# A change to a kernel

A Trainium2 kernel in raw Bass. Each change is traced through the code before it is run; then its result is given, and at the end why.

## The inputs

From the reference program:

~~~python
D_MODEL = 1024
BATCH = 1
SEQ = 512
DEPTH = 1
DEC_BATCH = 8
DEC_SEQ = 4
PAST_LEN = 512
PAGE_SIZE = 128
ATTN_W = D_MODEL // 2
POOL_W = D_MODEL - ATTN_W
HEAD_DIM = 64
QK_HEAD = 2 * HEAD_DIM
VAL_DIM = 2 * HEAD_DIM
N_HEADS = ATTN_W // VAL_DIM
QK_W = N_HEADS * QK_HEAD
POOL_WINDOWS = (2, 4, 8, 16)
N_POOL_GROUPS = len(POOL_WINDOWS)
POOL_GROUP_W = POOL_W // N_POOL_GROUPS
POOL_BUF = max(POOL_WINDOWS) - 1
IN_W = POOL_W + 2 * QK_W + N_HEADS * VAL_DIM
MIX_W = POOL_W + N_HEADS * VAL_DIM
N_EXPERTS = 32
TOP_K = 4
D_FF = D_MODEL
SWIGLU_LIMIT = 7.0
SWIGLU_ALPHA = 1.702
EXPERT_BLOCK = 128
Q_BLOCK = 128
RMS_EPS = 1e-6
NEG_INF = -1e30
kernel_name = 'hymba_pool_diffattn_moe_step'
_drawn_inputs = setup_inputs
def setup_inputs(seed: int = 0) -> dict:
    key = jax.random.key(seed)
    ks = jax.random.split(key, 26)
    f32 = jnp.float32
    n_pages = PAST_LEN // PAGE_SIZE
    n_used = DEC_BATCH * n_pages
    n_phys = n_used + max(1, n_used // 4)
    def nrm(k, shape, s):
        return jax.random.normal(k, shape, f32) * s
    page_table = jax.random.permutation(ks[5], n_phys)[:n_used].reshape(DEC_BATCH, n_pages).astype(jnp.int32)
    return {
        'x_prompt': nrm(ks[0], (BATCH, SEQ, D_MODEL), 1.0),
        'x_sample': nrm(ks[1], (DEC_BATCH, DEC_SEQ, D_MODEL), 1.0),
        'state_pool': nrm(ks[2], (DEPTH, DEC_BATCH, POOL_BUF, POOL_W), 1.0),
        'cache_k': nrm(ks[3], (DEPTH, n_phys, PAGE_SIZE, N_HEADS, QK_HEAD), 1.0),
        'cache_v': nrm(ks[4], (DEPTH, n_phys, PAGE_SIZE, N_HEADS, VAL_DIM), 1.0),
        'page_table': page_table,
        'norm1_g': 1.0 + nrm(ks[6], (DEPTH, D_MODEL), 0.02),
        'w_in': nrm(ks[7], (DEPTH, D_MODEL, IN_W), D_MODEL ** -0.5),
        'pool_w': nrm(ks[8], (DEPTH, N_POOL_GROUPS, POOL_GROUP_W, POOL_GROUP_W), POOL_GROUP_W ** -0.5),
        'pool_scale': 1.0 + nrm(ks[9], (DEPTH, POOL_W), 0.1),
        'lambda_q1': nrm(ks[10], (DEPTH, HEAD_DIM), 0.1),
        'lambda_k1': nrm(ks[11], (DEPTH, HEAD_DIM), 0.1),
        'lambda_q2': nrm(ks[12], (DEPTH, HEAD_DIM), 0.1),
        'lambda_k2': nrm(ks[13], (DEPTH, HEAD_DIM), 0.1),
        'subln_g': 1.0 + nrm(ks[14], (DEPTH, VAL_DIM), 0.02),
        'w_out': nrm(ks[15], (DEPTH, MIX_W, D_MODEL), MIX_W ** -0.5),
        'norm2_g': 1.0 + nrm(ks[16], (DEPTH, D_MODEL), 0.02),
        'router_w': nrm(ks[17], (DEPTH, D_MODEL, N_EXPERTS), D_MODEL ** -0.5),
        'router_b': nrm(ks[18], (DEPTH, N_EXPERTS), 0.01),
        'w1': nrm(ks[19], (DEPTH, N_EXPERTS, D_MODEL, 2 * D_FF), D_MODEL ** -0.5),
        'b1': nrm(ks[20], (DEPTH, N_EXPERTS, 2 * D_FF), 0.01),
        'w2': nrm(ks[21], (DEPTH, N_EXPERTS, D_FF, D_MODEL), D_FF ** -0.5),
        'b2': nrm(ks[22], (DEPTH, N_EXPERTS, D_MODEL), 0.01),
        'normf_g': 1.0 + nrm(ks[23], (D_MODEL,), 0.02),
    }
def setup_inputs(seed=0):
    import zlib
    import numpy as np
    out = dict(_drawn_inputs(seed))
    spreads = {}
    factors = {'lambda_q1': 3.948, 'b1': 8.0, 'b2': 8.0, 'normf_g': 2.903}
    for name, (base, spread) in spreads.items():
        noise = np.random.default_rng([zlib.crc32(name.encode()), seed]).standard_normal(out[name].shape)
        drawn = base * np.exp(spread * noise) if base else spread * noise
        out[name] = jnp.asarray(drawn.astype(out[name].dtype))
    for name, factor in factors.items():
        out[name] = (out[name] * factor).astype(out[name].dtype)
    return out
~~~

## The kernel

This version passes the check below. Parts that the changes do not touch are left out, as marked.

~~~python
# ... lines 1 to 3 stand in the diff
from concourse import mybir
ALU = mybir.AluOpType
ACT = mybir.ActivationFunctionType
F32 = mybir.dt.float32
F32R = mybir.dt.float32r
I32 = mybir.dt.int32
U32 = mybir.dt.uint32
AX = mybir.AxisListType.X
P = 128
D = 1024
SEQ = 512
NB = 8
# ... lines 16 to 22 left out
PAGES = 4
POOLW = 512
BUF = 15
NE = 32
TOPK = 4
KT = D // P
# ... lines 29 to 35 stand in the diff
RAW, RING = 4, 4
CH = 2048
W1C, W2C = 8, 4
PER = W1C + W2C
PRO = 12
# ... lines 41 to 49 left out
A_ACT, A_G, A_SIG, A_L, A_Y, A_TMP = 7168, 8192, 9216, 10240, 11264, 12288
# ... lines 51 to 53 left out
ARENA = 13312
# ... lines 55 to 60 left out
C_EPS = C_EYE + NE
# ... lines 62 to 111 left out
def build(nc, a):
# ... lines 113 to 116 left out
    h2_dram = nc.dram_tensor("h2_rows", [NTOK, D], F32).ap()
    y_dram = nc.dram_tensor("expert_rows", [NTOK * TOPK, D], F32).ap()
    with ExitStack() as ctx:
        def sb(name, shape, dt=F32):
            return ctx.enter_context(nc.sbuf_tensor(name, shape, dt))
        def sem(name):
            return ctx.enter_context(nc.semaphore(name))
# ... lines 124 to 128 left out
        ar = sb("arena", [P, ARENA])
        bias_r = sb("bias_r", [2 * NE, 3 * D], F32R)
# ... lines 131 to 133 left out
        st = sb("stats", [P, 64])
# ... lines 135 to 150 left out
        ps = ctx.enter_context(nc.psum_tensor("ps", [P, 8, 512], F32))
        def A(at, *shape):
            n = int(np.prod(shape))
            v = ar[:, at:at + n]
            if len(shape) == 2:
                v = v.rearrange("p (a b) -> p a b", a=shape[0])
            if len(shape) == 3:
                v = v.rearrange("p (a b c) -> p a b c", a=shape[0], b=shape[1])
            return v
        ident = cst[:, C_ID:C_ID + P]
        lamv, gsub = A(A_LAM, 4 * HD), A(A_GSUB, P)
        slots = A(6784, P)
        rbias, lgt, sel, oh4, kv4 = A(A_RT, NE), A(A_RT + 32, NE), A(A_RT + 64, NT, NE), A(A_RT + 224, 4, NE), A(A_RT + 352, 4, NE)
        before = A(A_CUM, NT + 1, NE)
        tri, ones = A(A_TRI, P), A(A_TRI + P, P)
        iota = cst[:, C_IOTA:C_IOTA + 640]
        v_nat, q_t, k_t = A(A_V, NT, 512), A(A_QT, H, NTOK), A(A_KT, H, NTOK)
        dist, dist_s = A(A_DIST, 512), A(A_DIST + 512, 576)
        k_nat, u_smp = A(A_KN, NT, 512), A(A_US, 512)
        u_nat = raw[:, 3, :].rearrange("p (t n) -> p t n", t=4)
        band = A(A_BAND, 4, 3, P)
        sband = A(A_BAND + 1536, 4, 2, 32)
        x_buf = raw[:, 1, :].rearrange("p (a n) -> p a n", a=2)
        xn, g1 = [raw[:, 2, 0:D], A(A_XN, D)], raw[:, 2, D:2 * D]
# ... lines 175 to 177 left out
        kt_s, q_blk = raw[:, 3, 0:1024].rearrange("p (a n) -> p a n", a=2), raw[:, 3, 1024:2048].rearrange("p (a n) -> p a n", a=32)
        pr = A(A_P, 4, 512)
        aa, at_sb = A(A_A, 2, 512), A(A_AT, 2, 512)
        o_nat, o_sq = A(A_ON, 512), A(A_SQ, 512)
# ... lines 182 to 188 stand in the diff
        eps = cst[:, C_EPS:C_EPS + 1]
        choices = [A(A_XG, 4 * D), A(A_XG + 4 * D, 4 * D)]
        choices += [y[:, i:i + 2, :].rearrange("p s n -> p (s n)").bitcast(F32) for y, i in ((hi, 0), (hi, 2), (lo, 0))]
        def y_fin(t):
            return raw[:, t // 2, D * (t % 2):D * (t % 2) + D]
        def sample_cols(y, t):
            return y[:, 4:8, 512 + 16 * t:528 + 16 * t].rearrange("p h (b q) -> p h b q", q=NS)
        def every_32(src):
            return src.rearrange("p h (b x) -> p h b x", x=32)[:, :, :, 0:NS]
# ... lines 198 to 201 left out
        s_x = [sem(f"x_loaded{i}") for i in range(2)]
        s_cst = sem("constants_loaded")
        s_g1 = sem("g1_loaded")
        s_late = sem("pool_inputs_loaded")
        s_raw = [sem(f"raw_loaded{i}") for i in range(RAW)]
        s_hi, s_lo = sem("hi_done"), sem("lo_done")
        s_pad, s_ss, s_rt, s_xn, s_tp = sem("pads_zeroed"), sem("squares_summed"), sem("root_done"), sem("xn_done"), sem("xn_transposed")
        s_th, s_tl = sem("xt_hi_done"), sem("xt_lo_done")
        s_dve, s_act_c, s_pool_c = sem("dve_chain"), sem("act_chain"), sem("pool_chain")
        s_bh, s_lam, s_lame = sem("bias_rounded"), sem("lambda_dots"), sem("lambda_exps")
        s_z, s_ze = sem("z_unit_done"), sem("z_unit_out")
        s_kt, s_kte = sem("k_transposed"), sem("kt_out")
        s_d, s_de, s_po, s_ph, s_pl = sem("pool_diff"), sem("pool_diff_out"), sem("pool_lin"), sem("pool_hi"), sem("pool_lo")
        s_sc, s_sb, s_mx, s_e = sem("scores_done"), sem("scores_biased"), sem("max_done"), sem("exp_done")
        s_a, s_atr, s_ate, s_pv = sem("weights_done"), sem("weights_transposed"), sem("weights_t_out"), sem("pv_done")
        s_oc = sem("o_copied")
        s_os, s_or, s_on, s_ot, s_oh_, s_ol = (sem(n) for n in ("o_squares", "o_root", "o_normed", "o_transposed", "o_hi", "o_lo"))
        s_pg = [sem(f"pages_loaded{i}") for i in range(3)]
        s_qb, s_kp, s_kc, s_sss = sem("q_blocks"), sem("pages_used"), sem("page_t_out"), sem("sample_scores")
        s_smx, s_se, s_sa, s_ptr, s_pe = (sem(n) for n in ("sample_max", "sample_exp", "sample_weights", "sample_wt", "sample_wt_out"))
        s_xr, s_w, s_he = [sem(f"x_reloaded{i}") for i in range(3)], sem("w_out_unit"), sem("h_unit")
        s_n2, s_r2, s_h2, s_h2d, s_h2t, s_h2e, s_lg, s_lge = (sem(n) for n in ("n2_squares", "n2_root", "h2_done", "h2_stored", "h2_transposed", "h2t_out", "router_done", "logits_out"))
        s_gm, s_ge, s_sel, s_rk, s_tab = sem("gate_max"), sem("gate_exp"), sem("selected"), sem("ranks"), sem("tables_done")
        s_cum = sem("selections_summed")
        s_pcz = sem("p_columns_zeroed")
        s_late2 = sem("router_inputs_loaded")
        s_ohd, s_ix, s_ixe, s_gat = sem("onehot_done"), sem("index_product"), sem("index_out"), sem("rows_gathered")
# ... lines 229 to 235 stand in the diff
        s_gf, s_fs, s_fr, s_fo = sem("gf_loaded"), sem("final_squares"), sem("final_root"), sem("final_done")
        s_out, s_outp, s_ust = sem("outputs_stored"), sem("caches_stored"), sem("u_stored")
        s_fd = sem("final_done_on_vector")
        s_fc, s_fk, s_fn = sem("final_reciprocal"), sem("gated_sum_chain"), sem("final_normalised")
        s_carry = sem("carries_waits")
        block = ctx.enter_context(nc.Block())
        def first(m):
            return PRO + W1C + PER * (m - 1)
        def second(m):
            return PRO + W1C + PER * m + W1C
        EXTRA = PRO + PER * NE
        assert EXTRA % RAW == 0 and EXTRA % RING == 0 and PRO % RAW == 0
        def slot_count(g, off):
            return g * 2, off
        class Chunks:
# ... lines 251 to 256 left out
            def number(self, j):
                return self.step * PER + (self.base + j)
            def loaded(self, j):
                before = PRO if self.raw_slot(j) == 0 else 0
                return self.step * (16 * PER // RAW) + 16 * (before + (self.base + j - PRO) // RAW + 1)
# ... lines 262 to 274 left out
        def _(sp):
            def load_x(t):
                src, r = x_in[t]
# ... lines 278 to 280 left out
                sp.dma_start(x_buf[0:n, t % 2, :], src[r:r + n, :]).then_inc(s_x[t % 2], 16)
            def load_pro(g):
                if g:
                    sp.wait_ge(s_lo, g)
                src = w_in[:, :, 256 * g:256 * g + 256] if g < 8 else w_out[:, :, 256 * (g - 8):256 * (g - 8) + 256]
                sp.dma_start(raw[:, 0, :].rearrange("p (k n) -> p k n", k=KT), src).then_inc(s_raw[0], 16)
            load_x(0)
            sp.dma_start(g1, a["norm1_g"].to_broadcast([P, D])).then_inc(s_g1, 16)
# ... lines 289 to 295 left out
            for half in range(2):
                rows = slice(NE * half, NE * half + NE)
                sp.dma_start(ar[rows, 0:2 * D], a["b1"][0]).then_inc(s_cst, 16)
                sp.dma_start(ar[rows, 2 * D:3 * D], a["b2"][0]).then_inc(s_cst, 16)
            for i, n in enumerate(("lambda_q1", "lambda_k1", "lambda_q2", "lambda_k2")):
                sp.dma_start(lamv[:, i * HD:(i + 1) * HD], a[n].to_broadcast([P, HD])).then_inc(s_cst, 16)
            sp.dma_start(gsub, a["subln_g"].to_broadcast([P, P])).then_inc(s_cst, 16)
            with nc.allow_non_contiguous_dma("512 words"):
                sp.dma_start(psc[:], a["pool_scale"][0].rearrange("(g p) -> p g", p=P)).then_inc(s_cst, 16)
            sp.dma_start(pt[:], a["page_table"].rearrange("b n -> (b n)").rearrange("(a n) -> a n", a=1)).then_inc(s_cst, 16)
            sp.dma_start(ar[:, A_DIST:A_DIST + 1088], a["c_dist"]).then_inc(s_cst, 16)
            sp.dma_start(ar[:, A_BAND:A_BAND + 1792], a["c_band"]).then_inc(s_cst, 16)
# ... lines 308 to 311 left out
            for g in range(3, PRO):
                load_pro(g)
            sp.wait_ge(s_cst, 16 * 13)
            number = [sp.value_load(pt[0:1, i:i + 1], min_val=0, max_val=a["cache_k"].shape[1] - 1) for i in range(NB * PAGES)]
            def load_pages(cache, b, s):
                if s == 0:
                    sp.wait_ge(s_lo, PRO)
# ... lines 319 to 322 left out
                for n in range(PAGES):
                    sp.dma_start(page[:, PAGES * (s % 3) + n, :],
                                 a[cache][0][bass.ds(number[b * PAGES + n], 1)].rearrange("a t h d -> (a t) (h d)")).then_inc(s_pg[s % 3], 16)
# ... lines 326 to 329 left out
            def load_expert(ck, j, e, k, second_half):
                if second_half:
                    src = a["w2"][0][bass.ds(e, 1), 256 * k:256 * k + 256, :].rearrange("a (k p) n -> p (a k) n", p=P)
                    dst = raw[:, ck.raw_slot(j), :].rearrange("p (k n) -> p k n", k=2)
                else:
                    src = a["w1"][0][bass.ds(e, 1), P * k:P * k + P, :].rearrange("a p n -> (a p) n")
                    dst = raw[:, ck.raw_slot(j), :]
                return sp.dma_start(dst, src).then_inc(s_raw[ck.raw_slot(j)], 16)
            start = Chunks(PRO, 0)
            for j in range(W1C):
# ... lines 340 to 346 left out
                if j >= RAW:
                    sp.wait_ge(s_lo, PRO + j - RAW + 1)
                load_expert(start, j, 0, j, False)
            def body_loads(n):
                ck = Chunks(PRO + W1C, n)
                for j in range(PER):
                    sp.wait_ge(s_lo, ck.number(j) - RAW + 1)
                    if j < W1C:
                        load_expert(ck, j, n + 1, j, False)
                    else:
                        load_expert(ck, j, n, j - W1C, True)
# ... lines 358 to 360 left out
            tail = Chunks(PRO + W1C + PER * (NE - 1), 0)
            for j in range(W2C):
                sp.wait_ge(s_lo, tail.number(j) - RAW + 1)
                load_expert(tail, j, NE - 1, j, True)
            sp.wait_ge(s_tab, 3)
            def further(e, r, i):
                ck = Chunks(EXTRA, i)
                for j in range(PER):
                    sp.wait_ge(s_lo, ck.number(j) - RAW + 1)
                    load_expert(ck, j, e, j % W1C, j >= W1C)
# ... lines 371 to 373 left out
            sp.wait_ge(s_pc, PER * NE)
            sp.wait_ge(s_gat, 16 * (NE + 2))
            sp.wait_ge(s_sca, 16 * NE)
            sp.dma_start(raw[:, 3, 0:D], a["normf_g"].rearrange("(a n) -> a n", a=1).to_broadcast([P, D])).then_inc(s_gf, 16)
# ... lines 378 to 392 left out
        @block.gpsimd
        def _(pool):
            pool.memset(t_hi[:, :, NTOK:640].bitcast(F32), 0.0)
            pool.memset(t_lo[:, :, NTOK:640].bitcast(F32), 0.0)
# ... lines 397 to 402 stand in the diff
            pool.dma_start(a["new_pool_sample"][0, :, 0:BUF - NS, :], a["state_pool"][0, :, NS:BUF, :]).then_inc(s_outp, 16)
            def store(nat, prompt, sample):
                pool.dma_start(a[prompt][0, 0].rearrange("(t p) h d -> p t (h d)", p=P), nat[:, 0:4, :]).then_inc(s_outp, 16)
                pool.dma_start(a[sample][0].rearrange("b t h d -> (b t) (h d)"), nat[0:32, 4, :]).then_inc(s_outp, 16)
# ... lines 407 to 418 left out
            def reload_x(t, signal):
                src, r = x_in[t]
                n = TILES[t][1]
                pool.dma_start(h_res[0:n, SLOT_H[t], :], src[r:r + n, :]).then_inc(signal, 16)
# ... lines 423 to 428 left out
            pool.dma_start(g2, a["norm2_g"].to_broadcast([P, D])).then_inc(s_late2, 16)
            pool.dma_start(rbias, a["router_b"].to_broadcast([P, NE])).then_inc(s_late2, 16)
            pool.dma_start(ar[:, A_TRI:A_TRI + 2 * P], a["c_tri"]).then_inc(s_late2, 16)
# ... lines 432 to 442 left out
            def alone():
                pool.sem_inc(s_carry, 1)
            def make_onehot(m, column, rows, chain):
                if not isinstance(m, int) or m > 0:
                    pool.wait_ge(s_ix, m)
                alone()
# ... lines 449 to 451 left out
                if isinstance(m, int) and m == 0:
                    return
                alone()
# ... lines 455 to 457 left out
            def gather(m, column, chain, before):
                pool.wait_ge(s_ixe, m + 1)
                if not isinstance(m, int) or m > 0:
                    pool.wait_ge(s_xt, before)
                    pool.wait_ge(s_gat, m * 16)
                alone()
                pool.tensor_copy(idx_g[:], idx[:, bass.ds(column, 1), 0]).then_inc(s_pool_c, 1)
                pool.wait_ge(s_pool_c, chain + 3)
                alone()
# ... lines 467 to 483 stand in the diff
                alone()
                pool.tensor_copy(idx_s[:], idx[:, bass.ds(column, 1), 1]).then_inc(s_pool_c, 1)
                pool.wait_ge(s_pool_c, chain + 1)
                pool.wait_ge(s_ye, m + 1)
                alone()
                pool.indirect_dma_start(out=y_dram, out_offset=bass.IndirectOffsetOnAxis(ap=idx_s[:, 0:1], axis=0),
                                        in_=y_sb, in_offset=None,
                                        bounds_check=NTOK * TOPK - 1, oob_is_err=False).then_inc(s_sca, 16)
            for m in range(3):
# ... lines 493 to 512 stand in the diff
                chain = i * 5 + (4 * NE + 8)
                pool.wait_ge(s_ix, i + (NE + 2))
                alone()
# ... lines 516 to 523 stand in the diff
            further_blocks(pool, further)
            pool.wait_ge(s_gf, 16)
            for p, t in enumerate(FINAL[0:3]):
                n = TILES[t][1]
                pool.wait_ge(s_fn, p + 1)
                pool.tensor_tensor(y_fin(t)[0:n, :], y_fin(t)[0:n, :], raw[0:n, 3, 0:D], ALU.mult).then_inc(s_fo, 1)
        @block.scalar
        def _(act_e):
# ... lines 532 to 542 left out
            def norm1_sums(t):
# ... lines 544 to 547 left out
                act_e.activation(st[0:n, 8 + t:9 + t], st[0:n, 2 + t:3 + t], ACT.Sqrt, scale=1.0 / D, bias=eps[0:n]).then_inc(s_rt, 1)
            act_e.wait_ge(s_g1, 32)
            norm1_sums(0)
            for t, (_, n) in enumerate(TILES):
                if t + 1 < NT:
                    norm1_sums(t + 1)
                act_e.wait_ge(s_tp, t + 1)
                if t == 0:
                    act_e.wait_ge(s_pad, 1)
                src = ps[:, 2 * (t % 2):2 * (t % 2) + 2, :].rearrange("p b (k c) -> p (b k) c", c=P)[:, :, 0:n]
                act_e.activation(t_hi[:, :, P * t:P * t + n], src, ACT.Copy).then_inc(s_th, 1)
# ... lines 559 to 565 stand in the diff
                act_e.activation(st[:, 16:18], st[:, 14:16], ACT.Exp).then_inc(s_lame, 1)
                act_e.wait_ge(s_bh, 2)
            for i, (c, kind, t, part) in enumerate(UNITS):
                if i in (1, 3):
                    pro_hi(2 + i // 2)
# ... lines 571 to 576 left out
                if kind == "q":
                    h = 2 * (c - 2) + t
                    n = NTOK // 2
                    act_e.activation(q_t[:, h, n * part:n * part + n], ps[:, bank, 0:n], ACT.Copy, scale=HD ** -0.5).then_inc(s_ze, 1)
# ... lines 581 to 594 left out
            def pool_hi(g):
                act_e.wait_ge(s_po, g + 1)
                b = 4 + 2 * (g % 2)
                act_e.activation(t_hi[:, g, 0:512], ps[:, b, :], ACT.Copy, scale=psc[:, g:g + 1])
                act_e.activation(t_hi[:, g, 512:544], ps[:, b + 1, 0:32], ACT.Copy, scale=psc[:, g:g + 1]).then_inc(s_ph, 1)
# ... lines 600 to 605 left out
            def o_root(i, n):
                act_e.wait_ge(s_os, i + 1)
                act_e.activation(st[0:n, 28:32], st[0:n, 28:32], ACT.Sqrt, scale=1.0 / P, bias=eps[0:n]).then_inc(s_or, 1)
            def o_hi(i):
                act_e.wait_ge(s_ot, i + 1)
                src = ps[:, 7, :].rearrange("p (h c) -> p h c", c=P)
                if i < 4:
                    act_e.activation(t_hi[:, 4:8, P * i:P * i + P], src, ACT.Copy).then_inc(s_oh_, 1)
                else:
                    act_e.activation(sample_cols(t_hi, i - 4), every_32(src), ACT.Copy).then_inc(s_oh_, 1)
# ... lines 616 to 651 left out
            start = Chunks(PRO, 0)
            def norm2_sums(t):
# ... lines 654 to 657 left out
                act_e.activation(st[0:n, 36 + t:37 + t], st[0:n, 36 + t:37 + t], ACT.Sqrt, scale=1.0 / D, bias=eps[0:n]).then_inc(s_r2, 1)
            def h2_out(t):
# ... lines 660 to 663 left out
                src = ps[:, 0:2, :].rearrange("p b (k c) -> p (b k) c", c=P)[:, :, 0:n]
                act_e.activation(h2_t[:, t % 2, :].rearrange("p (k c) -> p k c", c=P)[:, :, 0:n], src, ACT.Copy).then_inc(s_h2e, 1)
# ... lines 666 to 678 left out
            act_e.activation(st[:, 60:61], eps, ACT.Sqrt)
            norm2_sums(4)
            act_e.activation(st[:, 61:62], eps, ACT.Exp)
# ... lines 682 to 686 left out
            def expert_hi(ck, j):
                act_e.wait_ge(s_pc, ck.number(j) - PRO - RING + 1)
                split_hi(ck.raw_slot(j), ck.slot(j), ck.loaded(j))
            def rows_hi(m, src_sem, done, dst):
                act_e.wait_ge(src_sem, m + 1)
                src = ps[:, 6:8, :].rearrange("p b (k c) -> p (b k) c", c=P)
# ... lines 693 to 704 stand in the diff
                    act_e.wait_ge(s_sca, m * 16)
                act_e.activation(y_sb, ps[:, 4:6, :].rearrange("p b n -> p (b n)"), ACT.Copy).then_inc(s_ye, 1)
            act_e.wait_ge(s_w, 20)
            for j in range(RING):
# ... lines 709 to 724 stand in the diff
                for j in range(j0, before_act):
                    expert_hi(ck, j)
                    if j == 2:
                        y_out(n - 1, ck.number(0) - PRO)
# ... lines 729 to 740 stand in the diff
            tail = Chunks(PRO + W1C + PER * (NE - 1), 0)
            for j in range(3):
                expert_hi(tail, j)
            y_out(NE - 2, tail.number(0) - PRO)
            rows_hi(NE - 1, s_at, s_ah, act_hi)
            selector(sel_w2, NE - 1).then_inc(s_bs, 1)
            expert_hi(tail, 3)
            y_out(NE - 1, PER * NE)
            act_e.wait_ge(s_tab, 3)
            def further(e, r, i):
                ck = Chunks(EXTRA, i)
                rows_hi(i + (NE + 1), s_xt, s_xh, x_hi)
                selector(sel_w1, e)
# ... lines 754 to 761 stand in the diff
                y_out(i + NE, ck.number(PER) - PRO)
                act_e.wait_ge(s_sca, i * 16 + 16 * (NE + 1))
                act_e.sem_inc(s_carry, 1)
            further_blocks(act_e, further)
            def normalised(p):
# ... lines 767 to 769 left out
                act_e.activation(y_fin(t)[0:n, :], h_res[0:n, SLOT_H[t], :], ACT.Copy, scale=st[0:n, 50 + t:51 + t]).then_inc(s_fn, 1)
            for p, t in enumerate(FINAL):
                n = TILES[t][1]
                act_e.wait_ge(s_fs, p + 1)
                act_e.activation(raw[0:n, 3, D:2 * D], h_res[0:n, SLOT_H[t], :], ACT.Square, accum_out=st[0:n, 50 + t:51 + t]).then_inc(s_fr, 1)
                act_e.wait_ge(s_fr, 2 * p + 1)
                act_e.activation(st[0:n, 50 + t:51 + t], st[0:n, 50 + t:51 + t], ACT.Sqrt, scale=1.0 / D, bias=eps[0:n]).then_inc(s_fr, 1)
# ... lines 777 to 779 left out
        def _(v):
# ... lines 781 to 790 left out
            def norm1_rows(t):
# ... lines 792 to 796 left out
                v.scalar_tensor_tensor(out=xn[t % 2][0:n, :], in0=x_buf[0:n, t % 2, :], scalar=st[0:n, 2 + t:3 + t], in1=g1[0:n, :],
                                       op0=ALU.mult, op1=ALU.mult).then_inc(s_xn, 1)
            v.wait_ge(s_g1, 32)
            norm1_rows(0)
            for t, (_, n) in enumerate(TILES):
# ... lines 802 to 804 left out
                src = ps[:, 2 * (t % 2):2 * (t % 2) + 2, :].rearrange("p b (k c) -> p (b k) c", c=P)[:, :, 0:n]
                v.tensor_tensor(t_lo[:, :, P * t:P * t + n], src, t_hi[:, :, P * t:P * t + n].bitcast(F32), ALU.subtract).then_inc(s_tl, 1)
# ... lines 807 to 810 left out
            v.wait_ge(s_cst, 16 * 13)
            v.wait_ge(s_bh, 1)
            v.scalar_tensor_tensor(out=bias_r[:], in0=bias_r[:].bitcast(F32), scalar=cst[0:2 * NE, C_NEGM:C_NEGM + 1],
                                   in1=ar[0:2 * NE, 0:3 * D], op0=ALU.mult, op1=ALU.add).then_inc(s_bh, 1)
            lv = lamv.rearrange("p (a b n) -> p a b n", a=2, b=2)
            link(v.tensor_tensor(lv[:, :, 0, :], lv[:, :, 0, :], lv[:, :, 1, :], ALU.mult))
            v.tensor_reduce(st[:, 14:16], lv[:, :, 0, :], AX, ALU.add).then_inc(s_lam, 1)
# ... lines 818 to 821 left out
            link(v.tensor_scalar(st[:, 18:19], cst[:, C_M1:C_M1 + 1], neglam, cst[:, C_M0:C_M0 + 1], ALU.mult, ALU.add))
            link(v.tensor_scalar(gsub, gsub, 1.0 - LAMBDA_INIT, None, ALU.mult))
# ... lines 824 to 835 left out
            for g in range(4):
                v.wait_ge(s_ph, g + 1)
                b = 4 + 2 * (g % 2)
                v.scalar_tensor_tensor(out=t_lo[:, g, 0:512], in0=ps[:, b, :], scalar=psc[:, g:g + 1],
                                       in1=t_hi[:, g, 0:512].bitcast(F32), op0=ALU.mult, op1=ALU.subtract)
                v.scalar_tensor_tensor(out=t_lo[:, g, 512:544], in0=ps[:, b + 1, 0:32], scalar=psc[:, g:g + 1],
                                       in1=t_hi[:, g, 512:544].bitcast(F32), op0=ALU.mult, op1=ALU.subtract).then_inc(s_pl, 1)
            def o_squares(i):
# ... lines 844 to 847 left out
                link(v.tensor_tensor(o_sq, o_nat, o_nat, ALU.mult))
                v.tensor_reduce(st[:, 28:32], o_sq.rearrange("p (h c) -> p h c", c=P), AX, ALU.add).then_inc(s_os, 1)
            def o_norm(i):
# ... lines 851 to 853 left out
                link(v.tensor_tensor(ov, ov, st[:, 28:32].unsqueeze(2).to_broadcast([P, 4, P]), ALU.mult))
                v.tensor_tensor(ov, ov, gsub.unsqueeze(1).to_broadcast([P, 4, P]), ALU.mult).then_inc(s_on, 1)
            def o_lo(i):
                v.wait_ge(s_oh_, i + 1)
                src = ps[:, 7, :].rearrange("p (h c) -> p h c", c=P)
                if i < 4:
                    v.tensor_tensor(t_lo[:, 4:8, P * i:P * i + P], src, t_hi[:, 4:8, P * i:P * i + P].bitcast(F32), ALU.subtract).then_inc(s_ol, 1)
                else:
                    v.tensor_tensor(sample_cols(t_lo, i - 4), every_32(src), sample_cols(t_hi, i - 4).bitcast(F32), ALU.subtract).then_inc(s_ol, 1)
            def bias_max(i):
# ... lines 864 to 867 left out
                for c in range(2):
                    e = v.scalar_tensor_tensor(out=pr[:, p2 + c, 0:nk], in0=dist[:, 384 - P * qt:384 - P * qt + nk], scalar=-SLOPES[h],
                                               in1=ps[:, p2 + c, 0:nk], op0=ALU.mult, op1=ALU.add)
# ... lines 871 to 873 left out
            def weights(i):
# ... lines 875 to 878 left out
                link(v.tensor_tensor(st[:, 25 + p2:26 + p2], st[:, 25 + p2:26 + p2], neglam, ALU.mult))
                if i >= 2:
                    v.wait_ge(s_atr, i - 1)
                link(v.tensor_scalar(aa[:, i % 2, 0:nk], pr[:, p2, 0:nk], st[:, 24 + p2:25 + p2], None, ALU.mult))
                v.scalar_tensor_tensor(out=aa[:, i % 2, 0:nk], in0=pr[:, p2 + 1, 0:nk], scalar=st[:, 25 + p2:26 + p2],
                                       in1=aa[:, i % 2, 0:nk], op0=ALU.mult, op1=ALU.add).then_inc(s_a, 1)
                v.wait_ge(s_a, i + 1)
            def sample_queries():
                v.wait_ge(s_qb, 1)
                for h in range(H):
                    for c in range(2):
                        rows = slice(HD * c, HD * c + HD)
# ... lines 891 to 914 left out
            def sample_softmax(t):
                v.wait_ge(s_sss, 16 * (t + 1))
                v.scalar_tensor_tensor(out=s_smp[:, t, 0:512], in0=dist_s[:, 0:512], scalar=cst[:, C_SLOPE:C_SLOPE + 1],
                                       in1=ps[:, 4 + t, :], op0=ALU.mult, op1=ALU.add)
                link(v.scalar_tensor_tensor(out=s_smp[:, t, 512:544], in0=dist_s[:, 512 + 32 * t:544 + 32 * t], scalar=cst[:, C_SLOPE:C_SLOPE + 1],
                                            in1=ps[:, 3 + 3 * t, 0:32], op0=ALU.mult, op1=ALU.add))
# ... lines 921 to 923 left out
                link(v.tensor_tensor(st[:, 34 + t:35 + t], st[:, 34 + t:35 + t], st[:, 18:19], ALU.mult))
                v.tensor_scalar(s_smp[:, t, :], s_smp[:, t, :], st[:, 34 + t:35 + t], None, ALU.mult).then_inc(s_sa, 1)
            def sample_weights(t):
# ... lines 927 to 934 left out
                for k in range(4):
                    v.tensor_tensor(p_t[:, t, k, :].rearrange("p (x q) -> p x q", q=NS), p_t[:, t, k, :].rearrange("p (x q) -> p x q", q=NS), w[:, k, :, 1, :], ALU.add)
                v.tensor_tensor(pn, pn, wn[:, :, 1, :], ALU.add).then_inc(s_pe, 1)
            def residual(t, chunks=range(4)):
                n = TILES[t][1]
                v.wait_ge(s_xr[t // 2], 16 if t == 4 else 32)
                for c in chunks:
# ... lines 942 to 944 left out
                    v.tensor_tensor(dst, ps[0:n, 3 + i % 2, 0:256], dst, ALU.add).then_inc(s_he, 1)
            def norm2(t):
# ... lines 947 to 952 left out
                v.scalar_tensor_tensor(out=h2[0:n, t % 2, :], in0=h_res[0:n, SLOT_H[t], :], scalar=st[0:n, 36 + t:37 + t], in1=g2[0:n, :],
                                       op0=ALU.mult, op1=ALU.mult).then_inc(s_h2, 1)
            def choose(t):
# ... lines 956 to 959 left out
                v.tensor_tensor(lgt[0:n], ps[0:n, 2 + 3 * (t % 2), 0:NE], rbias[0:n], ALU.add).then_inc(s_lge, 1)
                v.wait_ge(s_lge, t + 1)
                link(v.max(top[0:n], lgt[0:n]))
                v.tensor_scalar(st[0:n, 44:45], top[0:n, 0:1], -1.0, None, ALU.mult).then_inc(s_gm, 1)
# ... lines 964 to 967 left out
                link(v.tensor_reduce(sel[0:n, t, :], oh4[0:n].rearrange("p k e -> p e k"), AX, ALU.add))
                v.tensor_tensor(before[:, t + 1, :], before[:, t, :], sel[:, t, :], ALU.add).then_inc(s_cum, 1)
                link(v.tensor_tensor(kv4[0:n], oh4[0:n], iota[0:n, 0:4].unsqueeze(2).to_broadcast([n, 4, NE]), ALU.mult))
                link(v.tensor_reduce(vals[0:n, t, 0:NE, 1], kv4[0:n].rearrange("p k e -> p e k"), AX, ALU.add))
                link(v.tensor_scalar(topf[0:n, 0:1], cst[0:n, C_TOK + t:C_TOK + t + 1], 4.0, 1.0, ALU.mult, ALU.add))
                v.tensor_scalar(vals[0:n, t, 0:NE, 1], vals[0:n, t, 0:NE, 1], topf[0:n, 0:1], None, ALU.add)
                link(v.tensor_scalar(vals[0:n, t, 0:NE, 0], ones[0:n, 0:NE], cst[0:n, C_TOK + t:C_TOK + t + 1], None, ALU.add))
                v.wait_ge(s_ge, t + 1)
                link(v.reciprocal(st[0:n, 46:47], st[0:n, 45:46]))
                v.tensor_scalar(gate[0:n, t, :], gate[0:n, t, :], st[0:n, 46:47], None, ALU.mult).then_inc(s_sel, 1)
# ... lines 978 to 986 left out
            start = Chunks(PRO, 0)
# ... lines 988 to 1011 left out
            link(v.scalar_tensor_tensor(out=ranks, in0=ps[:, 0, 0:NT * NE].rearrange("p (t e) -> p t e", e=NE), scalar=1.0, in1=sel[:], op0=ALU.add, op1=ALU.mult))
            v.tensor_scalar(ranks, ranks, -1.0, None, ALU.add).then_inc(s_tab, 1)
# ... lines 1014 to 1017 left out
            def expert_lo(ck, j):
                split_lo(ck.raw_slot(j), ck.slot(j), ck.number(j + 1))
            def indices(m, column, link_at):
                v.wait_ge(s_ix, m + 1)
                v.tensor_scalar(unused[:], ps[:, 6, 0:2], 0.0, UNUSED, ALU.is_equal, ALU.mult).then_inc(s_dve, 1)
                v.wait_ge(s_dve, link_at + 1)
                v.scalar_tensor_tensor(out=idx[:, bass.ds(column, 1), :].rearrange("p a b -> p (a b)"), in0=ps[:, 6, 0:2], scalar=-1.0, in1=unused[:],
                                       op0=ALU.add, op1=ALU.add).then_inc(s_ixe, 1)
            def rows_lo(m, hi_sem, done, dst, dst_hi):
                v.wait_ge(hi_sem, m + 1)
                src = ps[:, 6:8, :].rearrange("p b (k c) -> p (b k) c", c=P)
                v.tensor_tensor(dst, src, dst_hi.bitcast(F32), ALU.subtract).then_inc(done, 1)
            def clamp(m, half, w1_done):
# ... lines 1031 to 1040 stand in the diff
                            rank[:, :, 0:1].to_broadcast([P, NT, P]), ALU.is_equal).then_inc(s_ohd, 1)
            expert_lo(start, 0)
            indices(0, 0, base)
            expert_lo(start, 1)
            expert_lo(start, 2)
# ... lines 1046 to 1048 left out
            for j in range(RING, W1C):
                expert_lo(start, j)
                if j == 6:
                    rows_lo(1, s_xh, s_xl, x_lo, x_hi)
# ... lines 1053 to 1060 stand in the diff
                ck = Chunks(PRO + W1C, n)
                before_act = 6 if j0 == 4 else 4
                for j in range(j0, before_act):
                    expert_lo(ck, j)
                rows_lo(n, s_ah, s_al, act_lo, act_hi)
                if before_act == 4:
                    expert_lo(ck, 4)
# ... lines 1068 to 1075 stand in the diff
            with v.Fori(1, NE - 1) as n:
                body(n)
            tail = Chunks(PRO + W1C + PER * (NE - 1), 0)
            for j in range(3):
                expert_lo(tail, j)
            rows_lo(NE - 1, s_ah, s_al, act_lo, act_hi)
            expert_lo(tail, 3)
            after = base + NE + 2
            def further(e, r, i):
                ck = Chunks(EXTRA, i)
                indices(i + (NE + 2), SPARE, i + after)
# ... lines 1087 to 1094 stand in the diff
                v.wait_ge(s_sca, i * 16 + 16 * (NE + 1))
                v.sem_inc(s_carry, 1)
            further_blocks(v, further)
            def gated_sum(p):
                t = FINAL[p]
# ... lines 1100 to 1103 left out
                for k in range(TOPK):
                    e = v.scalar_tensor_tensor(out=h, in0=rows[0:n, k, :], scalar=gate[0:n, t, k:k + 1], in1=h, op0=ALU.mult, op1=ALU.add)
# ... lines 1106 to 1110 left out
            for p, t in enumerate(FINAL):
# ... lines 1112 to 1116 left out
                if p >= 3:
                    v.wait_ge(s_fc, p + 1)
                    v.wait_ge(s_gf, 16)
                    v.scalar_tensor_tensor(out=y_fin(t)[0:n, :], in0=h_res[0:n, SLOT_H[t], :], scalar=st[0:n, 50 + t:51 + t],
                                           in1=raw[0:n, 3, 0:D], op0=ALU.mult, op1=ALU.mult).then_inc(s_fd, 1)
        @block.tensor
        def _(pe):
# ... lines 1124 to 1136 left out
            def k_transposes(hp):
# ... lines 1138 to 1140 left out
                for hh in range(2):
                    cols = slice(P * (2 * hp + hh), P * (2 * hp + hh) + P)
                    for t in range(4):
                        pe.transpose(ps[:, 2 * hh, P * t:P * t + P], k_nat[:, t, cols], ident)
                    last = pe.transpose(ps[:, 2 * hh + 1, 0:32], k_nat[0:32, 4, cols], ident[0:32, 0:32])
# ... lines 1146 to 1172 left out
            def diff(g):
# ... lines 1174 to 1176 left out
                ch = slice(P * g, P * g + P)
# ... lines 1178 to 1199 left out
            def scores(i):
# ... lines 1201 to 1204 left out
                for c in range(2):
                    rows = slice(HD * c, HD * c + HD)
# ... lines 1207 to 1251 left out
            for m in range(NB * H):
# ... lines 1253 to 1258 left out
                rows = slice(32 * (b % 4), 32 * (b % 4) + 32)
# ... lines 1260 to 1269 left out
            def sample_values(b):
# ... lines 1271 to 1275 left out
                for h in range(H):
                    x = 5 * 64 * t + NS * (H * (b % 4) + h)
                    rows = slice(32 * (b % 4), 32 * (b % 4) + 32)
# ... lines 1279 to 1343 left out
            def index_product(m):
                pe.wait_ge(s_ohd, m + 1)
                if isinstance(m, int) and m == 0:
# ... lines 1347 to 1350 left out
            def row_transposes(src, wait, value, done):
                pe.wait_ge(wait, value)
                for k in range(KT):
                    last = pe.transpose(ps[:, 6 + k // 4, P * (k % 4):P * (k % 4) + P], src[:, P * k:P * k + P], ident)
                last.then_inc(done, 1)
            def x_transposes(m, gathered):
                if not isinstance(m, int) or m > 0:
                    pe.wait_ge(s_xl, m)
                row_transposes(xg, s_gat, gathered * 16, s_xt)
            def act_transposes(m):
                row_transposes(act, s_ac, m * 2 + 2, s_at)
            def expert_chunk(ck, j, lhs, k, banks, first_k, bias):
                pe.wait_ge(s_lo, ck.number(j + 1))
# ... lines 1364 to 1375 left out
                        last = pe.matmul(ps[:, base_bank + b, :], pick[:], bias_r[:, col + 512 * b:col + 512 * b + 512], start=False, stop=True)
                last.then_inc(s_pc, 1)
            def w1(ck, j, m, selected, rows_ready, rows=(x_hi, x_lo)):
                if j == 0:
# ... lines 1380 to 1385 stand in the diff
            def w2(ck, j, m, selected):
                k = j % 4
                if k == 0:
                    pe.wait_ge(s_al, m + 1)
                    if not isinstance(m, int) or m > 0:
# ... lines 1391 to 1393 left out
                expert_chunk(ck, j, (act_hi, act_lo), k, 2, k == 0, (sel_w2, 2 * D) if k == W2C - 1 else None)
# ... lines 1395 to 1397 left out
            start = Chunks(PRO, 0)
            for j in range(W1C):
# ... lines 1400 to 1405 left out
            def body(n):
                ck = Chunks(PRO + W1C, n)
                for j in range(W1C):
                    if j == 2:
                        if isinstance(n, int):
# ... lines 1411 to 1419 left out
                for j in range(W1C, PER):
# ... lines 1421 to 1426 left out
            tail = Chunks(PRO + W1C + PER * (NE - 1), 0)
# ... lines 1428 to 1431 left out
            def further(e, r, i):
# ... lines 1433 to 1436 left out
                for j in range(W1C):
                    w1(ck, j, i + NE, i + (NE + 2), i + (NE + 2))
                act_transposes(i + NE)
                for j in range(W1C, PER):
# ... lines 1441 to 1444 left out
_OUTS = [
    ("y_prompt", (1, SEQ, D)), ("y_sample", (NB, NS, D)),
# ... lines 1447 to 1455 left out
def kernel(**inputs):
    import concourse.bacc as bacc
    from concourse.bass_utils import run_bass_kernel_spmd as run
# ... lines 1459 to 1464 left out
~~~

## The check

Each version is built for the chip and then run in the instruction-level simulator with its race detector on. The run must end, and the outputs must be finite and agree with the reference within bounds. A version can fail by a data race, a semaphore race, a deadlock, NaN or inf, wrong values, a read of memory that it has not written, or a refusal by the build. The simulator fills memory that was never written with NaN and refuses most reads of bytes that still belong to an earlier tile.

## Change 1, to the kernel above

~~~diff
--- before.py
+++ after.py
@@ -1,3 +1,4 @@
+import math
 from contextlib import ExitStack
 import numpy as np
 import concourse.bass as bass
@@ -29,7 +30,7 @@
 EPS = 1e-6
 LAMBDA_INIT = 0.2
 LIMIT = 7.0
-ALPHA = 1.702
+GATED_TOP = 7.0 / (1.0 + math.exp(-1.702 * 7.0))
 WINDOWS = (2, 4, 8, 16)
 SLOPES = [2.0 ** (-8.0 * (h + 1) / H) for h in range(H)]
 MASKED = 1e34
@@ -182,7 +183,7 @@
         s_smp, p_t = A(A_S, 2, 544), A(A_PT, 2, 5, 64)
         p_cols = A(A_PT, 2 * 5 * 64 + 32)
         h_res, xg, onehot = A(A_H, NT, D), A(A_XG, D), A(A_OH, NT, P)
-        act, glu, sig, lin, y_sb, tmp = (A(v, D) for v in (A_ACT, A_G, A_SIG, A_L, A_Y, A_TMP))
+        act, glu, lin, y_sb = (A(v, D) for v in (A_ACT, A_G, A_L, A_Y))
         g2, h2_t, rw = A(A_G2, D), A(A_H2T, 2, D), A(A_RW, KT, NE)
         h2 = raw[:, 3, :].rearrange("p (a n) -> p a n", a=2)
         sq1, sq2 = A(A_SQ1, D), A(A_SQ2, D)
@@ -229,7 +230,8 @@
         s_xt, s_xh, s_xl = sem("rows_transposed"), sem("rows_hi"), sem("rows_lo")
         s_bs = sem("bias_selector")
         s_pc = sem("chunk_multiplied")
-        s_g, s_s, s_l, s_t, s_ac = sem("glu_clamped"), sem("sigmoid_done"), sem("lin_clamped"), sem("gated"), sem("act_done")
+        s_s, s_l, s_ac = sem("glu_times_sigmoid"), sem("lin_clamped"), sem("act_done")
+        s_b1 = sem("lin_bias_raised")
         s_at, s_ah, s_al = sem("act_transposed"), sem("act_hi_done"), sem("act_lo_done")
         s_ye, s_sca = sem("y_out"), sem("rows_scattered")
         s_fy = [sem(f"choices_loaded{i}") for i in range(NT)]
@@ -397,6 +399,9 @@
             pool.memset(gate[:], 0.0)
             pool.memset(rank[:], -1.0)
             pool.memset(vals[:], 0.0).then_inc(s_pad, 1)
+            pool.wait_ge(s_cst, 16 * 13)
+            lin_bias = ar[0:2 * NE, 0:2 * D].rearrange("p (n two) -> p two n", two=2)[:, 1, :]
+            pool.tensor_scalar(lin_bias, lin_bias, 1.0, None, ALU.add).then_inc(s_b1, 1)
             pool.wait_ge(s_ze, LAST_UNIT[1])
             pool.dma_start(a["new_pool_prompt"][0, 0], u_nat[P - BUF:P, 3, :]).then_inc(s_ust, 16)
             pool.dma_start(a["new_pool_sample"][0, :, BUF - NS:BUF, :], u_smp[0:32, :]).then_inc(s_ust, 16)
@@ -467,17 +472,6 @@
                 pool.indirect_dma_start(out=xg, out_offset=None, in_=h2_dram,
                                         in_offset=bass.IndirectOffsetOnAxis(ap=idx_g[:, 0:1], axis=0),
                                         bounds_check=NTOK - 1, oob_is_err=False).then_inc(s_gat, 16)
-            def gated(m, half):
-                cols = slice(512 * half, 512 * half + 512)
-                pool.wait_ge(s_l, m * 2 + (half + 1))
-                alone()
-                pool.tensor_scalar(lin[:, cols], lin[:, cols], 1.0, None, ALU.add).then_inc(s_t, 1)
-                pool.wait_ge(s_s, m * 2 + (half + 1))
-                pool.tensor_tensor(tmp[:, cols], glu[:, cols], sig[:, cols], ALU.mult).then_inc(s_t, 1)
-                pool.wait_ge(s_t, m * 4 + (2 * half + 2))
-                if not isinstance(m, int) or m > 0:
-                    pool.wait_ge(s_at, m)
-                pool.tensor_tensor(act[:, cols], tmp[:, cols], lin[:, cols], ALU.mult).then_inc(s_ac, 1)
             def scatter(m, column, chain):
                 if not isinstance(m, int) or m > 0:
                     pool.wait_ge(s_sca, m * 16)
@@ -493,20 +487,13 @@
                 make_onehot(m, m, iota[:, 0:P], 3 * m + (m > 0))
                 if m == 0:
                     pool.memset(xg, 0.0).then_inc(s_pool_c, 1)
-                if m == 2:
-                    gated(0, 0)
-                    gated(0, 1)
                 gather(m, m, 1 + 3 * m, m)
             make_onehot(3, 3, iota[:, 0:P], 10)
             gather(3, 3, 10, 3)
-            gated(1, 0)
-            gated(1, 1)
             with pool.Fori(1, NE - 1) as n:
                 scatter(n - 1, n - 1, n * 4 + 9)
                 make_onehot(n + 3, n + 3, iota[:, 0:P], n * 4 + 10)
                 gather(n + 3, n + 3, n * 4 + 10, n + 3)
-                gated(n + 1, 0)
-                gated(n + 1, 1)
             scatter(NE - 2, NE - 2, 4 * NE + 5)
             scatter(NE - 1, NE - 1, 4 * NE + 6)
             def further(e, r, i):
@@ -516,8 +503,6 @@
                 pool.tensor_copy(slots, iota[:, bass.ds(r * P + P, P)]).then_inc(s_pool_c, 1)
                 make_onehot(i + (NE + 2), e, slots, chain)
                 gather(i + (NE + 2), SPARE, chain, i + (NE + 1))
-                for half in range(2):
-                    gated(i + NE, half)
                 scatter(i + NE, SPARE, chain + 3)
                 pool.wait_ge(s_sca, i * 16 + 16 * (NE + 1))
                 pool.sem_inc(s_carry, 1)
@@ -559,7 +544,7 @@
                 if t in (0, 3):
                     pro_hi(t // 3)
             def biases():
-                act_e.wait_ge(s_cst, 16 * 13)
+                act_e.wait_ge(s_b1, 1)
                 act_e.activation(bias_r[:], ar[0:2 * NE, 0:3 * D], ACT.Copy).then_inc(s_bh, 1)
             def lambda_exps():
                 act_e.wait_ge(s_lam, 1)
@@ -693,12 +678,13 @@
                 act_e.activation(dst, src, ACT.Copy).then_inc(done, 1)
             def selector(dst, e):
                 return act_e.activation(dst[:], cst[0:2 * NE, bass.ds(C_EYE + e, 1)].to_broadcast([2 * NE, P]), ACT.Copy)
-            def sigmoid(m, half):
+            def gated(m, half, w1_done):
                 cols = slice(512 * half, 512 * half + 512)
-                act_e.wait_ge(s_g, m * 2 + (half + 1))
+                src = ps[:, 2 * half:2 * half + 2, :].rearrange("p b (n two) -> p two (b n)", two=2)
+                act_e.wait_ge(s_pc, w1_done)
                 if not isinstance(m, int) or m > 0:
                     act_e.wait_ge(s_ac, m * 2)
-                act_e.activation(sig[:, cols], glu[:, cols], ACT.Sigmoid, scale=ALPHA).then_inc(s_s, 1)
+                act_e.activation(glu[:, cols], src[:, 0, :], ACT.Gelu_apprx_sigmoid).then_inc(s_s, 1)
             def y_out(m, done):
                 act_e.wait_ge(s_pc, done)
                 if not isinstance(m, int) or m > 0:
@@ -709,16 +695,17 @@
                 split_hi(start.raw_slot(j), start.slot(j), start.loaded(j))
             rows_hi(0, s_xt, s_xh, first_hi)
             selector(sel_w1, 0).then_inc(s_bs, 1)
-            act_e.activation(st[:, 62:63], eps, ACT.Sigmoid)
+            act_e.activation(st[:, 62:63], eps, ACT.Gelu_apprx_sigmoid)
             for j in range(RING, W1C):
                 expert_hi(start, j)
                 if j == 6:
                     rows_hi(1, s_xt, s_xh, x_hi)
             head = Chunks(PRO + W1C, 0)
-            for j in range(4):
+            for j in range(3):
                 expert_hi(head, j)
-            sigmoid(0, 0)
-            sigmoid(0, 1)
+            gated(0, 0, W1C)
+            gated(0, 1, W1C)
+            expert_hi(head, 3)
             def body(n, j0=0):
                 ck = Chunks(PRO + W1C, n)
                 before_act = 6 if j0 == 4 else 4
@@ -729,12 +716,12 @@
                 rows_hi(n, s_at, s_ah, act_hi)
                 selector(sel_w1, n + 1)
                 selector(sel_w2, n).then_inc(s_bs, 1)
-                for j in range(before_act, PER):
+                for j in range(before_act, PER - 1):
                     expert_hi(ck, j)
-                act_e.wait_ge(s_pc, ck.number(W1C) - PRO)
+                gated(n + 1, 0, ck.number(W1C) - PRO)
+                gated(n + 1, 1, ck.number(W1C) - PRO)
+                expert_hi(ck, PER - 1)
                 rows_hi(n + 2, s_xt, s_xh, x_hi)
-                sigmoid(n + 1, 0)
-                sigmoid(n + 1, 1)
             body(0, 4)
             with act_e.Fori(1, NE - 1) as n:
                 body(n)
@@ -754,8 +741,8 @@
                 selector(sel_w2, e).then_inc(s_bs, 1)
                 for j in range(W1C):
                     expert_hi(ck, j)
-                sigmoid(i + NE, 0)
-                sigmoid(i + NE, 1)
+                gated(i + NE, 0, ck.number(W1C) - PRO)
+                gated(i + NE, 1, ck.number(W1C) - PRO)
                 rows_hi(i + NE, s_at, s_ah, act_hi)
                 for j in range(W1C, PER):
                     expert_hi(ck, j)
@@ -1031,10 +1018,20 @@
                 cols = slice(512 * half, 512 * half + 512)
                 src = ps[:, 2 * half:2 * half + 2, :].rearrange("p b (n two) -> p two (b n)", two=2)
                 v.wait_ge(s_pc, w1_done)
+                v.tensor_scalar(lin[:, cols], src[:, 1, :], 1.0 + LIMIT, 1.0 - LIMIT, ALU.min, ALU.max).then_inc(s_l, 1)
+            def gate_lin(m, half):
+                cols = slice(512 * half, 512 * half + 512)
+                v.wait_ge(s_l, m * 2 + (half + 1))
+                v.wait_ge(s_s, m * 2 + (half + 1))
                 if not isinstance(m, int) or m > 0:
-                    v.wait_ge(s_ac, m * 2)
-                v.tensor_scalar(glu[:, cols], src[:, 0, :], LIMIT, None, ALU.min).then_inc(s_g, 1)
-                v.tensor_scalar(lin[:, cols], src[:, 1, :], LIMIT, -LIMIT, ALU.min, ALU.max).then_inc(s_l, 1)
+                    v.wait_ge(s_at, m)
+                v.scalar_tensor_tensor(out=act[:, cols], in0=glu[:, cols], scalar=GATED_TOP, in1=lin[:, cols],
+                                       op0=ALU.min, op1=ALU.mult).then_inc(s_ac, 1)
+            def gating(m, w1_done):
+                clamp(m, 0, w1_done)
+                clamp(m, 1, w1_done)
+                gate_lin(m, 0)
+                gate_lin(m, 1)
             base = chain[0]
             v.wait_ge(s_lge, NT)
             v.tensor_tensor(onehot, iota[:, 0:P].unsqueeze(1).to_broadcast([P, NT, P]),
@@ -1053,8 +1050,7 @@
             head = Chunks(PRO + W1C, 0)
             for j in range(3):
                 expert_lo(head, j)
-            clamp(0, 0, W1C)
-            clamp(0, 1, W1C)
+            gating(0, W1C)
             expert_lo(head, 3)
             indices(2, 2, base + 2)
             def body(n, j0=0):
@@ -1068,8 +1064,7 @@
                 indices(n + 3, n + 3, n + (base + 3))
                 for j in range(max(5, before_act), 11):
                     expert_lo(ck, j)
-                clamp(n + 1, 0, ck.number(W1C) - PRO)
-                clamp(n + 1, 1, ck.number(W1C) - PRO)
+                gating(n + 1, ck.number(W1C) - PRO)
                 expert_lo(ck, 11)
                 rows_lo(n + 2, s_xh, s_xl, x_lo, x_hi)
             body(0, 4)
@@ -1087,8 +1082,7 @@
                 rows_lo(i + (NE + 1), s_xh, s_xl, x_lo, x_hi)
                 for j in range(W1C):
                     expert_lo(ck, j)
-                for half in range(2):
-                    clamp(i + NE, half, ck.number(W1C) - PRO)
+                gating(i + NE, ck.number(W1C) - PRO)
                 rows_lo(i + NE, s_ah, s_al, act_lo, act_hi)
                 for j in range(W1C, PER):
                     expert_lo(ck, j)
@@ -1380,6 +1374,7 @@
                     pe.wait_ge(s_xl, rows_ready)
                     if not isinstance(m, int) or m > 0:
                         pe.wait_ge(s_l, m * 2)
+                        pe.wait_ge(s_s, m * 2)
                 if j == W1C - 1:
                     pe.wait_ge(s_bs, selected)
                 expert_chunk(ck, j, rows, j, 4, j == 0, (sel_w1, 0) if j == W1C - 1 else None)
~~~

### Trace

**Step 1. Hunks in order.**
- Import of `math`. `ALPHA` goes and `GATED_TOP` = 7/(1+e^(-11.914)) ≈ 6.99995 comes in.
- The arena views `sig` and `tmp` go; `act`, `glu`, `lin`, `y_sb` keep their offsets.
- Semaphores `s_g` and `s_t` go. `s_s` is renamed and `s_b1` is new.
- gpsimd: a wait on `s_cst`, then an in-place +1 on odd columns of `ar[0:64, 0:2048]`. `gated` and all its calls are removed.
- scalar: `biases` waits on `s_b1`. `sigmoid` becomes `gated`, which reads PSUM banks 0–3 and writes `glu`. Its place moves in head, body and further.
- vector: `clamp` writes only `lin`, with bounds 8 and -6. The new `gate_lin` writes `act`, and `gating` calls both.
- tensor: `w1` at j = 0 also waits `s_s >= m*2`.

**Step 2. Is the arithmetic the same?** The old act was min(x,7)·sigmoid(1.702·min(x,7))·(clamp(l,-7,7)+1). Now `Gelu_apprx_sigmoid` gives g(x)=x·sigmoid(1.702x), then `min` with g(7). For positive x, g rises, so g(min(x,7)) = min(g(x),g(7)). For negative x, g is below zero and the min does nothing. The linear half has +1 inside its bias, and clamp(l+1,-6,8) = clamp(l,-7,7)+1. The odd columns of b1 feed `src[:, 1, :]`, and the pool view picks `[:, 1, :]` of the same pairing. The values agree.

**Step 3. Does the raised bias reach both bias rows, and in order?** The loads with `s_cst` are four for b1/b2, four lambdas, then gsub, psc, pt, dist and band: 13, matching `16 * 13`. Pool waits for all of them and writes partitions 0–63, both copies. Scalar waits `s_b1` before rounding into `bias_r`, so the b2 bytes are ordered through pool's wait. Vector's residual pass waits `s_bh` 1 and reads the same raised `ar`, so hi and lo agree. The operand is SBUF and the op is plain, which GpSimd may run. Pool's earlier `s_pad` increment precedes the new wait, and the constant loads need nothing later from pool. This closes.

**Step 4. Pool without `gated`.** The removed waits were on `s_l`, `s_s`, `s_t` and `s_at`. The chain counts on `s_pool_c` never included `gated`, whose instructions incremented `s_t` and `s_ac`. `gather` keeps `s_xt` and `s_gat`; `scatter` keeps `s_ye`. So `xg`, `idx_g`, `idx_s` and `y_sb` keep their own guards. No printed wait still names `s_g` or `s_t`.

**Step 5. Counts of `s_s`, `s_l`, `s_ac`.** Each expert gives two of each. For m=0, gated brings `s_s` to 2, and gate_lin halves wait 1 and 2 on `s_l` and `s_s`; `s_ac` ends at 2, which `act_transposes(0)` waits for. For m=15 the gate_lin waits are 31 and 32. The last body, n=30, handles m=31 and ends at 64. Further i=0 has m=32: scalar waits `s_ac` 64, met. One engine increments each semaphore.

**Step 6. Reuse of buffers.** `glu` of m is written after `s_ac >= 2m`, when vector's last read of m-1 is complete. `act` of m is written after `s_at >= m`, when the transposes of m-1 are done. `lin` of m follows gate_lin of m-1 on vector, and also follows `s_pc`, which PE reaches for m's tail only beyond transposes that waited on `s_ac`. The same-engine read of `lin` is guarded by `s_l`; the Trainium skill's VectorE page says program order alone is not enough, and this wait supplies the rest. PE overwrites banks 0–3 for m only after `s_l` and `s_s` reach 2m, so both readers are finished.

**Step 7. Deadlock?** In head, `expert_hi` j=0,1,2 need `s_pc` 5, 6, 7. `gated` needs 8 and j=3 also needs 8. PE reaches 8 from start chunks alone. Vector finishes lo 0–2 before gating and awaits scalar's gated(0). In body n, number(0)=20+12n. Chunk 10 needs `s_pc` 15+12n; gated and chunk 11 both need 16+12n, the end of w1. gated(n+1) needs `s_ac` 2(n+1), from the previous gating. Vector's lo 0–10 need only hi 0–10, issued before gated, and its `s_at` n+1 serves rows that both engines processed earlier in the body. For n=15 the values are 195 and 196; for n=30, 375 and 376. In further, hi and lo 0–7 precede both. No cycle shows in the printed lines; the PE lines around the transposes are left out.

**Step 8. New operands.** Scalar reads PSUM fp32 at step 2 over two banks and writes SBUF, which is legal. `scalar_tensor_tensor` takes two SBUF inputs, both on partition 0, with an immediate. The function name appears among the activation table sets, and `Copy` is filler in each set.

**Step 9. Who reads banks 0–3 now, and when?** Scalar: `act_e.wait_ge(s_pc, w1_done)` then reads `src[:, 0, :]` of `ps[:, 2 * half:2 * half + 2, :]`. Vector: `v.wait_ge(s_pc, w1_done)` then reads `src[:, 1, :]` of the same slice. For m=0, half 0, both wait for 8 and then touch banks 0 and 1 on all 128 partitions. Does a semaphore stand between them? Scalar's other wait is `s_ac` 2m, about the previous expert. Vector's `s_s` wait sits in `gate_lin`, after both clamps. Neither orders the two reads. The old code had vector alone read these banks; scalar took `glu` from SBUF after `s_g`. Elsewhere the hi/lo pairs, such as `rows_lo` waiting `hi_sem`, are ordered.

**Step 10. Do two reads of disjoint columns matter?** The even and odd elements share banks and quadrants. The Trainium skill's PSUM page says two engines on one bank and quadrant at once raise a collision error, a ScalarE read against a VectorE read and disjoint columns included, and the hardware does not stall. Both engines are released by the same increment, and each read spans 512 elements per partition. The overlap returns on every expert: m=1 in body(0), m=16, m=31 and the further blocks. No printed line separates them.

**Step 11. Weighing.** The arithmetic, counts, reuse and waits hold. The one fault is the unordered reading of banks 0–3 by scalar and vector, first met at gated(0, 0) against clamp(0, 0). It is a PSUM bank conflict on practically any schedule. What remains uncertain is whether the checker counts two reads as a conflict; if it does not, the rest points to a pass. The forecast is a bank conflict reported as a race.

Verdict before the run: it fails with a data race (chance of passing: 40 in 100).

### Result

The version failed with a data race.

~~~text
PsumBankConflict: PSUM bank conflict (core 0): Activation READ(ps) and the earlier DVE READ(ps) both use PSUM bank 0, partitions 0-31, and nothing orders them: the earlier instruction is DVE instruction #375 and engine Activation is only synchronized with DVE instructions through #371.
Prior Instruction I-2889 : DVE TensorScalarPtr wait:S[chunk_multiplied]>=8 out=[dt.float32@arena_set+10240:[[13312, 128], [1, 512]]] in=[dt.float32@ps_set+1:[[4096, 128], [2, 512]], 8, -6] op0=AluOpType.min reverse0=False op1=AluOpType.max reverse1=False apply_transpose=False is_tensor_scalar_addr=False is_scalar_tensor_tensor=False is_tensor_tensor_scan=False negate_second_output=False  update:S[lin_clamped]++1
Current Instruction I-1762 : ACT Activation wait:S[chunk_multiplied]>=8 out=[dt.float32@arena_set+8192:[[13312, 128], [1, 512]]] in=[dt.float32@ps_set:[[4096, 128], [2, 512]], 0, 1, 0] func=ActivationFunctionType.Gelu_apprx_sigmoid  update:S[glu_times_sigmoid]++1
~~~

## Trying a fix

Steps 9 and 10 found this fault. DVE instruction #375 is the clamp(0, 0) read and I-1762 is gated(0, 0). A repair must order each half's two reads; waiting on `s_s` inside `clamp` does that at every call with an existing semaphore.

~~~diff
--- before.py
+++ after.py
@@ -1019,4 +1019,5 @@
                 src = ps[:, 2 * half:2 * half + 2, :].rearrange("p b (n two) -> p two (b n)", two=2)
                 v.wait_ge(s_pc, w1_done)
+                v.wait_ge(s_s, m * 2 + (half + 1))
                 v.tensor_scalar(lin[:, cols], src[:, 1, :], 1.0 + LIMIT, 1.0 - LIMIT, ALU.min, ALU.max).then_inc(s_l, 1)
             def gate_lin(m, half):
~~~

Vector now reads each pair of banks only after scalar's read of that pair. Scalar's next expert waits for `s_ac`, so the reverse order holds too. `gate_lin` already waited for the same counts, and `gated` needs only the previous expert's `s_ac`, so no new cycle arises. The risk is a fault that the conflict hid: the activation's values, or the moved writers of `act` and `glu` against left-out uses of the arena. Chance of passing: 80 in 100.

The patched version passed the check.

The added wait stands in `clamp`, so it separates the two reads in every half; the pass exposes no second fault, and the patched version was not run on a chip. It cures the fault and keeps the change. Given up is vector's read of a half alongside scalar's read of that half. The `s_s` wait in `gate_lin` now repeats a count already met. "`gated` needs only the previous expert's `s_ac`" is false: `act_e.wait_ge(s_pc, w1_done)` also holds it.

## Why change 1 failed

The rule comes from the message and the Trainium skill's PSUM page: two engines may not use one bank and quadrant at once, reads against reads included. Before the change, vector alone read the w1 result in these banks; scalar took `glu` from the arena after `s_g`.

A run on a chip could go wrong too: that page reports an error and mostly wrong data for colliding ScalarE and VectorE reads, and both engines wait on the same count.

The trace in hindsight. The forecast was right. Steps 9 and 10 decided it.

Step 1 is false in "Its place moves in head, body and further": in `further` the `gated` calls stand where the `sigmoid` calls stood, after the eight `expert_hi` calls and before `rows_hi(i + NE, ...)`; the place moves in head and body only.

The result settles the doubt in step 11: two reads do count as a conflict. The message reports only the first conflict; it does not show the recurrences in step 10 at m=1, 16, 31 and in further blocks. Steps 6 and 7 rest partly on left-out tensor lines. The patched version passed with one added wait, which agrees with step 11 that the rest of the change holds.

To carry over. When a change lets a second engine read or write a PSUM bank in a quadrant that another engine uses, check that semaphore waits, directly or through other waits, order the two accesses, since disjoint columns and two reads still collide.
